# A change to a kernel

A Trainium2 kernel in raw Bass. Each change is traced through the code before it is run; then its result is given, and at the end why.

## The inputs

From the reference program:

~~~python
D_MODEL = 1024
BATCH = 1
SEQ = 2048
DEPTH = 1
CTX_LEN = 256
GRID_W = 64
RMS_EPS = 1e-6
ROPE_BASE = 10000.0
GDN_HEADS = 4
GDN_DK = 128
GDN_DV = 128
GDN_QK_W = GDN_HEADS * GDN_DK
GDN_V_W = GDN_HEADS * GDN_DV
CONV_W = 5
CHUNK = 64
N_DIR = 2
FNET_GROUPS = 4
FNET_GROUP_CH = 64
FNET_W = FNET_GROUPS * FNET_GROUP_CH
NA_HEADS = 4
NA_DH = 64
NA_W = NA_HEADS * NA_DH
WIN_R = 8
WIN_C = 16
N_BRANCH = 3
N_EXPERTS = 16
EC_CAPACITY_FACTOR = 2
D_EXPERT = 1024
IN_SPLITS = (GDN_QK_W, GDN_QK_W, GDN_V_W, GDN_V_W, N_DIR * GDN_HEADS, N_DIR * GDN_HEADS,
             FNET_W, NA_W, NA_W, NA_W, N_BRANCH * D_MODEL)
N_IN = sum(IN_SPLITS)
kernel_name = 'hybrid_gdn_fnet_natten_ec_moe_dit'
_drawn_inputs = setup_inputs
def setup_inputs(seed: int = 0) -> dict:
    key = jax.random.key(seed)
    ks = jax.random.split(key, 26)
    f32 = jnp.float32
    L, D = DEPTH, D_MODEL
    nrm = lambda k, shape, s: jax.random.normal(k, shape, f32) * s
    dt = jnp.exp(jax.random.uniform(ks[11], (L, N_DIR, GDN_HEADS), f32, math.log(1e-3), math.log(1e-1)))
    return {
        'x': nrm(ks[0], (BATCH, SEQ, D), 1.0),
        'c': nrm(ks[1], (BATCH, D), 1.0),
        'ctx': nrm(ks[2], (BATCH, CTX_LEN, D), 1.0),
        'c_ctx': nrm(ks[3], (D,), 1.0),
        'w_mod': nrm(ks[4], (L, D, 6 * D), 0.5 * D ** -0.5),
        'b_mod': nrm(ks[5], (L, 6 * D), 0.01),
        'norm1_w': 1.0 + nrm(ks[6], (L, D), 0.1),
        'norm2_w': 1.0 + nrm(ks[7], (L, D), 0.1),
        'w_in': nrm(ks[8], (L, D, N_IN), D ** -0.5),
        'conv_w': nrm(ks[9], (L, CONV_W, 2 * GDN_QK_W + GDN_V_W), CONV_W ** -0.5),
        'a_log': jnp.log(jax.random.uniform(ks[10], (L, N_DIR, GDN_HEADS), f32, 1.0, 16.0)),
        'dt_bias': dt + jnp.log(-jnp.expm1(-dt)),
        'gdn_norm_w': 1.0 + nrm(ks[12], (L, GDN_DV), 0.1),
        'na_qn_w': 1.0 + nrm(ks[13], (L, NA_DH), 0.1),
        'na_kn_w': 1.0 + nrm(ks[14], (L, NA_DH), 0.1),
        'na_rpb': nrm(ks[15], (L, NA_HEADS, 2 * WIN_R - 1, 2 * WIN_C - 1), 0.1),
        'w_br_a': nrm(ks[16], (L, GDN_V_W, D), GDN_V_W ** -0.5),
        'w_br_b': nrm(ks[17], (L, FNET_W, D), FNET_W ** -0.5),
        'w_br_c': nrm(ks[18], (L, NA_W, D), NA_W ** -0.5),
        'w_out': nrm(ks[19], (L, D, D), D ** -0.5),
        'w_router': nrm(ks[20], (L, D, N_EXPERTS), D ** -0.5),
        'w_e_gate': nrm(ks[21], (L, N_EXPERTS, D, D_EXPERT), D ** -0.5),
        'w_e_up': nrm(ks[22], (L, N_EXPERTS, D, D_EXPERT), D ** -0.5),
        'w_e_down': nrm(ks[23], (L, N_EXPERTS, D_EXPERT, D), D_EXPERT ** -0.5),
    }
def setup_inputs(seed=0):
    import zlib
    import numpy as np
    out = dict(_drawn_inputs(seed))
    spreads = {}
    factors = {'ctx': 4.319,
     'b_mod': 6.684,
     'norm2_w': 3.073,
     'a_log': 4.632,
     'gdn_norm_w': 5.456,
     'na_qn_w': 8.0,
     'na_kn_w': 8.0,
     'na_rpb': 8.0}
    for name, (base, spread) in spreads.items():
        noise = np.random.default_rng([zlib.crc32(name.encode()), seed]).standard_normal(out[name].shape)
        drawn = base * np.exp(spread * noise) if base else spread * noise
        out[name] = __import__('jax').numpy.asarray(drawn.astype(out[name].dtype))
    for name, factor in factors.items():
        out[name] = (out[name] * factor).astype(out[name].dtype)
    return out
~~~

## The kernel

This version passes the check below. Parts that the changes do not touch are left out, as marked.

~~~python
from collections import namedtuple
from contextlib import ExitStack
import numpy as np
import concourse.bass as bass
from concourse import mybir
F32 = mybir.dt.float32
U32 = mybir.dt.uint32
I32 = mybir.dt.int32
F32R = mybir.dt.float32r
ACT = mybir.ActivationFunctionType
ALU = mybir.AluOpType
AX_X = mybir.AxisListType.X
P = 128
D = 1024
KD = D // P
CTX = 256
SEQ = 2048
T = CTX + SEQ
NT = T // P
CT = CTX // P
LT = SEQ // P
POS = NT + CT
EPS = 1e-6
H = 4
DK = 128
CONV = 5
PAD = CONV // 2
CONVW = T + 3 * PAD
CONVO = CONVW - 2 * PAD
GRID = 64
WR, WC = 8, 16
ROWS = SEQ // GRID
DH = 64
HP = 2
FN = 256
E = 16
CAP = 2 * SEQ // E
FE = 1024
NF = FE // P
NW = 3 * NF
RAW, CUT = NW // 2, NF
LEAD = CUT - 1
BLOCKS = [(0, CTX)] + [(CTX + 512 * b, 512) for b in range(4)]
NEG = -1e30
C_ID, C_ONE, C_BLK, C_ROT = 0, P, 2 * P, 3 * P
C_DIR = 4 * P
N_DIRT = 2
C_LEV = C_DIR + 2 * N_DIRT * P
N_LEV = 7
C_WIN = C_LEV + 2 * N_LEV * P
C_FLIP = C_WIN + GRID
C_W = C_FLIP + P
F_C4 = 0
F_N1 = F_C4 + FN
F_TW = F_N1 + 3 * P
F_K2 = F_TW + 2 * (SEQ // P)
F_W = F_K2 + 2 * P
K_SAME, K_PRE, K_BLK = 0, P, 2 * P
K_FOLD = 3 * P
K_SPR = K_FOLD + E // 2
# ... lines 61 to 67 stand in the diff
    def done(self, ins):
        self.n += 1
        return ins.then_inc(self.sem, 1)
    def settle(self):
        self.eng.wait_ge(self.sem, self.start + self.n)
def hold(eng, sem):
    eng.sem_inc(sem, 1)
def sbuf(nc, c, name, shape, dt=F32):
    return c.enter_context(nc.sbuf_tensor("sb_" + name, shape, dt))
def psum(nc, c, name, shape=(P, 512), dt=F32):
    return c.enter_context(nc.psum_tensor(name, list(shape), dt))
def sems(nc, c, prefix, names):
    made = {n: nc.alloc_semaphore(prefix + "_" + n) for n in names.split()}
    def clear():
        nc.clear_and_free_semaphores(list(made.values()))
        nc.all_engine_barrier()
    c.callback(clear)
    return namedtuple("Semaphores", list(made))(**made)
BANKS = 3
NB = len(BLOCKS)
TG = [(j, min(4, NT - j)) for j in range(0, NT, 4)]
NG = len(TG)
NROT = NB - 1
def before(b):
    if b >= BANKS:
        return b - BANKS, 0
    return max(x for x in range(NB) if x % BANKS == b), 1
def windows(eng, window):
    for kind in range(3):
        window((0, kind), (0, kind - 1) if kind > 0 else None, (0, kind - 2) if kind > 1 else None)
    with eng.Fori(1, H) as h:
        for kind in range(3):
            window((h, kind), (h - (kind == 0), (kind + 2) % 3), (h - (kind < 2), (kind + 1) % 3))
    window(None, (H - 1, 2), (H - 1, 1))
    window(None, None, (H - 1, 2))
def delta_inputs(nc, g, consts, eps):
    with ExitStack() as c:
        w = g.ring
        raw = sbuf(nc, c, "raw", [P, 3, CONVW])
        cv = sbuf(nc, c, "cv", [P, CONVO])
        sl = sbuf(nc, c, "sl", [P, 3, T])
        tt = sbuf(nc, c, "turned", [P, NT, P])
        rs = sbuf(nc, c, "rsb", [P, T])
        rope = sbuf(nc, c, "ropeb", [P, 2, SEQ])
        tmp = sbuf(nc, c, "tmp", [P, 512])
        cw = sbuf(nc, c, "cw", [P, H, 3, CONV])
        cc = sbuf(nc, c, "cc", [P, KD, 2])
        cs = sbuf(nc, c, "cs", [P, KD, 2])
        bcol = sbuf(nc, c, "bcol", [P, 2 * KD])
        n1 = sbuf(nc, c, "n1", [P, KD])
        wrow = sbuf(nc, c, "wrow", [P, 2, 512])
        acc = sbuf(nc, c, "acc", [P, 2, 512])
        flat_sl, flat_tt = sl[:].rearrange("p a t -> p (a t)"), tt[:].rearrange("p n c -> p (n c)")
        wcol = [flat_sl[:, i * 2 * D:(i + 1) * 2 * D] for i in range(3)] + [flat_tt[:, 0:2 * D], rs[:, 0:2 * D]]
        SLOTS = len(wcol)
        sqr = rope[:].rearrange("p a t -> p (a t)").rearrange("p (u k t) -> p u k t", u=2, k=4)
# ... lines 124 to 128 left out
        s = sems(nc, c, "di", "w0 w1 w2 tab zero conv proj rawp cdone silu sq sum root rec nrm perm mul rot tr trc stq stk stv stt "
# ... lines 130 to 138 left out
        nrs = acc
# ... lines 140 to 143 left out
        with nc.Block() as block:
            @block.sync
            def _(sp):
# ... lines 147 to 165 left out
                sp.dma_start(cw[:], g.conv_w).then_inc(s.tab, 16)
                sp.dma_start(consts[:, C_DIR:C_W], g.consts[:, C_DIR:C_W]).then_inc(s.rest, 16)
                sp.wait_ge(s.nsumh, 2 * NB)
                sp.dma_start(rope[:], g.rope).then_inc(s.tab, 16)
# ... lines 170 to 192 left out
            def _(pool):
# ... lines 194 to 202 left out
                def row_part(i):
                    k, j = i % KD, i // KD
                    dst = acc[:, j % 2]
# ... lines 206 to 243 left out
            def _(pe):
# ... lines 245 to 266 left out
                def sums(h, kind):
                    r = 2 * h + kind
                    pe.wait_ge(s.sq, r + 1)
                    for b, (t0, wd) in enumerate(BLOCKS):
                        wait(pe, s.root, NB * r + max(b - 1, 0))
                        nc.tensor.matmul(pn[:, b % 2, 0:wd], g.ones, cv[:, t0:t0 + wd], start=True, stop=True).then_inc(s.sum, 1)
                def transpose(h, kind):
# ... lines 274 to 278 left out
                    for j, (n0, cnt) in enumerate(TG):
                        wait(pe, s.trc, NG * m + max(j - 1, 0))
                        for i in range(cnt):
# ... lines 282 to 349 left out
            def _(act):
# ... lines 351 to 384 left out
                def activate(h, kind):
# ... lines 386 to 394 left out
                    if kind < 2:
                        own.settle()
                        nc.scalar.activation(cv[:, 0:T], sl[:, kind], ACT.Square).then_inc(s.sq, 1)
                def logs(h, kind):
                    r = 2 * h + kind
                    wait(act, s.nrm, r)
                    for b, (t0, wd) in enumerate(BLOCKS):
                        act.wait_ge(s.sum, NB * r + b + 1)
# ... lines 403 to 407 left out
                def copy_turned(h, kind):
                    m = 2 * h + kind - 1
                    wait(act, s.stt, 32 * m)
                    for j, (n0, cnt) in enumerate(TG):
                        act.wait_ge(s.tr, NG * m + j + 1)
                        nc.scalar.activation(tt[:, n0:n0 + cnt], pt[:, j % 2, 0:cnt * P], ACT.Copy).then_inc(s.trc, 1)
# ... lines 414 to 464 left out
            def _(dve):
# ... lines 466 to 473 left out
                own.done(nc.vector.tensor_tensor(g.mod1[:, 0], pcol[:, 0:KD], bcol[:, 0:KD, None].broadcast_to([P, KD, 2]), ALU.add))
                own.done(nc.vector.tensor_tensor(g.mod1[:, 1], pcol[:, KD:], bcol[:, KD:, None].broadcast_to([P, KD, 2]), ALU.add))
                own.settle()
                own.done(nc.vector.scalar_tensor_tensor(g.mod1[:, 1], g.mod1[:, 1], 1.0, n1[:, :, None].broadcast_to([P, KD, 2]),
                                                        ALU.add, ALU.mult))
                own.settle()
                for b, (t0, wd) in enumerate(BLOCKS):
                    which = 1 if b == 0 else 0
                    dve.wait_ge(s.nrs, b + 1)
                    for j in range(2):
                        part = g.hT[:, j * KH:(j + 1) * KH, t0:t0 + wd]
                        nc.vector.tensor_tensor(part, part, nrs[:, b % 2, None, 0:wd].broadcast_to([P, KH, wd]), ALU.mult).then_inc(s.nmul, 1)
# ... lines 486 to 489 left out
                dve.wait_ge(s.tab, 32)
                def convolve(h, kind, taps):
                    t = 3 * h + kind
                    if 0 in taps:
                        dve.wait_ge(s.rawp, NB * (t + 2))
                        wait(dve, s.silu, 2 * t)
                        if kind == 1:
                            dve.wait_ge(s.sum, NB * (2 * h + 1))
                        if kind == 2:
                            dve.wait_ge(s.sum, NB * (2 * h + 2))
# ... lines 500 to 511 left out
                def rotate(h, kind, b):
# ... lines 513 to 520 left out
                    own.settle()
# ... lines 522 to 539 left out
def mixer(nc, g):
# ... lines 541 to 591 left out
    with ExitStack() as c:
# ... lines 593 to 603 left out
        sm = sems(nc, c, "mi", "wt blk blkc ev evc z0 z1 tok vcp acp sq sum root rec nrm v")
        sd = sems(nc, c, "de", "par ea ay beta own sum ex gh tr row st")
# ... lines 606 to 613 left out
        x, y, t, acc, bet = (area[:, n * NT * 8:(n + 1) * NT * 8].rearrange("p (n h) -> p n h", h=8) for n in range(5))
# ... lines 615 to 621 left out
        v1 = zb[:].rearrange("p a t -> p (a t)")[:, 0:(LT - 1) * 2 * P].rearrange("p (n c) -> p n c", c=2 * P)
# ... lines 623 to 643 left out
        with nc.Block() as block:
            @block.sync
            def _(sp):
# ... lines 647 to 652 left out
                sp.dma_start(g.skew_d, rpad[:, None, :].broadcast_to([H * 15, GRID, 127])).then_inc(sa.sk, 16)
# ... lines 654 to 696 left out
            def _(pool):
# ... lines 698 to 709 left out
                def body(i, k):
# ... lines 711 to 714 left out
                    nc.gpsimd.tensor_tensor(qb[:, k % 2].rearrange("p (a t) -> p a t", a=2),
                                            g.qn[:, k % 2, bass.ds(at, GRID)][:, None, :].broadcast_to([P, 2, GRID]),
# ... lines 717 to 720 left out
            def _(pe):
# ... lines 722 to 736 left out
                def norm_sum(i):
# ... lines 738 to 740 left out
                    nc.tensor.matmul(pn[:, 0:wd], g.blk, sq[:, i % 2, 0:wd], start=True, stop=True).then_inc(sm.sum, 1)
                def decay_sums():
# ... lines 743 to 748 left out
                    last.then_inc(sd.sum, 1)
# ... lines 750 to 892 left out
            def _(act):
                a = nc.scalar.activation
                act.sem_inc(sm.ev, NL)
                def root(i):
                    wd = NORM[i][0].shape[-1]
                    act.wait_ge(sm.sum, i + 1)
                    wait(act, sm.nrm, i - 1)
                    a(rs[:, i % 2, 0:wd], pn[:, 0:wd], ACT.Sqrt, bias=g.eps[:, 0:1], scale=1.0 / DH).then_inc(sm.root, 1)
                def square(i, sem, done):
# ... lines 902 to 904 left out
                    wait(act, sm.sum, i - 1)
# ... lines 906 to 918 left out
                def exps(i, k):
# ... lines 920 to 923 left out
                    a(pb[:, u], sb[:, u], ACT.Exp, bias=mx[:, u, 1:2], accum_out=mx[:, u, 2:3]).then_inc(sa.ex, 1)
# ... lines 925 to 969 left out
                for n, (_, dst, ctx) in enumerate(REST, NZ):
                    for b in blocks(ctx):
# ... lines 972 to 985 left out
                        if (n, b) == (NZ, 3):
                            act.wait_ge(sd.sum, 1)
# ... lines 988 to 1019 left out
            def _(dve):
# ... lines 1021 to 1023 left out
                def decays():
# ... lines 1025 to 1027 left out
                    own.done(v.tensor_tensor(x, g.ab[:, :, 0:8], par[:, 1:2].broadcast_to([P, NT, 8]), ALU.add))
                    own.settle()
# ... lines 1030 to 1032 left out
                    own.settle()
                    own.done(v.tensor_scalar(t, y, 2.0, None, ALU.add))
                    own.settle()
                    own.done(v.reciprocal(t, t))
                    own.settle()
                    own.done(v.tensor_tensor(y, y, t, ALU.mult))
                    own.settle()
                    own.done(v.tensor_tensor(t, y, y, ALU.mult))
                    terms = 8
                    own.settle()
                    own.done(v.tensor_scalar(acc, t, 2.0 / (2 * terms + 1), 2.0 / (2 * terms - 1), ALU.mult, ALU.add))
                    for m in range(terms - 2, -1, -1):
                        own.settle()
                        own.done(v.tensor_tensor(acc, acc, t, ALU.mult))
                        own.settle()
                        own.done(v.tensor_scalar(acc, acc, 2.0 / (2 * m + 1), None, ALU.add))
                    own.settle()
                    own.done(v.tensor_tensor(acc, acc, y, ALU.mult))
                    own.settle()
                    own.done(v.tensor_tensor(x, x, acc, ALU.add))
                    own.settle()
                    dve.wait_ge(sd.ea, 1)
                    for d in range(2):
                        own.done(v.scalar_tensor_tensor(gdf[:, d, 0:NT], x[:, :, d * H:(d + 1) * H], -1.0,
                                                        par[:, 0:1, d * H:(d + 1) * H].broadcast_to([P, NT, H]), ALU.mult, ALU.mult))
                    own.settle()
# ... lines 1059 to 1062 left out
                    own.settle()
# ... lines 1064 to 1066 left out
                    own.settle()
                    dve.wait_ge(sd.ex, 4)
                    own.done(v.tensor_tensor(g.esb, g.esb, g.beta, ALU.mult))
                    own.settle()
# ... lines 1071 to 1077 left out
                def twiddle(q):
# ... lines 1079 to 1081 left out
                    tw = [f[:, 2 * q:2 * q + 2, None].broadcast_to([P, 2, FN]) for f in (twc, tws)]
# ... lines 1083 to 1119 left out
                for q in range(CH):
                    twiddle(q)
                    if q == CH // 2:
                        dve.wait_ge(sa.bt0, 64)
                        for hp in range(HP):
                            v.tensor_tensor(bt[:, hp], bt[:, hp], g.window[:, None, :].broadcast_to([P, 15, GRID]), ALU.add).then_inc(sa.pad, 1)
# ... lines 1126 to 1134 left out
def delta_rule(nc, g):
# ... lines 1136 to 1142 left out
    with ExitStack() as c:
# ... lines 1144 to 1152 left out
        after = sbuf(nc, c, "after", [P, 2, P], F32R)
        bank = [[psum(nc, c, f"dr{d}{b}", (P, H, P)) for b in "abcd"] for d in range(2)]
        names = ("ld0 ld1 gt mat exp sb dq kk mt qkp qkr qkv t0 me u0 vt pb pe pc vu t5 t5e um ke kg qg "
                 "ks r vp vn op su sup oe st0 st1 z aft held").split()
# ... lines 1157 to 1161 left out
        def heads(mask):
            return mask[:, None, :].broadcast_to([P, H, P])
# ... lines 1164 to 1184 left out
        with nc.Block() as block:
# ... lines 1186 to 1189 left out
            def col(t, d, at):
                return t[:, d, bass.ds(at, 1)].rearrange("p a h -> p (a h)")[:, :, None].broadcast_to([P, H, P])
# ... lines 1192 to 1223 left out
            def _(pool):
# ... lines 1225 to 1231 left out
                def renew(d, n, u):
                    q = s[d]
                    pool.wait_ge(q.vp, n + 1)
                    hold(pool, q.held)
# ... lines 1236 to 1259 left out
            def _(act):
# ... lines 1261 to 1276 left out
                def partial(d, n, lev):
                    q, (A, B, C_, D_) = s[d], bank[d]
                    act.wait_ge(q.pb, NL * n + lev)
                    wait(act, q.pc, NL * n + lev - 1)
                    a(pm[d][:, 0:H * HALF], flat(A)[:, 0:H * HALF], ACT.Copy).then_inc(q.pe, 1)
                def turned(d, n):
                    q, (A, B, C_, D_) = s[d], bank[d]
                    act.wait_ge(q.t5, n + 1)
                    act.wait_ge(q.pc, NL * n + NL - 1)
# ... lines 1286 to 1333 left out
            def _(pe):
# ... lines 1335 to 1353 left out
                def second(d, n, u, lev):
# ... lines 1355 to 1365 left out
                    last.then_inc(q.pc, 1)
# ... lines 1367 to 1490 left out
            def _(dve):
# ... lines 1492 to 1496 left out
                def mask(d, lev):
                    return g.level(1 - d, lev)[:, None, :].broadcast_to([P, H, P]).bitcast(U32)
                def update(d, n, u, lev):
                    q, (A, B, C_, D_) = s[d], bank[d]
                    dve.wait_ge(q.pc, NL * n + lev)
                    hold(dve, q.held)
# ... lines 1503 to 1516 left out
                def begin(d, n, u):
# ... lines 1518 to 1520 left out
                    hold(dve, q.held)
# ... lines 1522 to 1578 left out
def merge(nc, g):
# ... lines 1580 to 1585 left out
    with ExitStack() as c:
# ... lines 1587 to 1600 left out
        s = sems(nc, c, "me", "cst ldo ldh w0 w1 w2 w3 wh wl hh hl oh ol osum sq sum root inv rec oa gate sig br prod add y y0 y1 held")
# ... lines 1602 to 1619 left out
        def tiles(eng, b, more, tile):
# ... lines 1621 to 1625 left out
            for u in range(2):
                tile(b * KD + KD - 2 + u, u, False, u if more else None, not more and u == 1)
        with nc.Block() as block:
# ... lines 1629 to 1642 left out
            def _(pool):
# ... lines 1644 to 1655 left out
                def stores(b, tiles=KD // 2):
                    t0 = b * 512 if isinstance(b, int) else nc.gpsimd.snap(b * 512)
                    with nc.gpsimd.Fori(0, tiles) as jj:
                        for u in range(2):
                            j = nc.gpsimd.snap(jj * 2 + u)
                            pool.wait_ge(s.y, b * KD + jj * 2 + u + 1)
                            hold(pool, s.held)
# ... lines 1663 to 1674 left out
                with nc.gpsimd.Fori(0, NBK - 1) as b:
                    ahead = nc.gpsimd.snap(b + 1)
                    pool.wait_ge(s.oa, b + 1 + HEADS0)
                    hold(pool, s.held)
                    load_delta(ahead)
                    pool.wait_ge(s.ol, KD * (b + 1))
                    hold(pool, s.held)
# ... lines 1682 to 1693 left out
            def _(pe):
                def sums(b, heads):
# ... lines 1696 to 1698 left out
                    for h in heads:
# ... lines 1700 to 1702 left out
                        nc.tensor.matmul(pn[h % 2][:], g.ones, squares_first[h] if first else squares[:, h], start=True, stop=True).then_inc(s.sum, 1)
# ... lines 1704 to 1713 left out
                def block(b, more):
# ... lines 1715 to 1736 left out
                    tiles(nc.tensor, b, more, tile)
                blocks(nc.tensor, block)
            @block.scalar
            def _(act):
# ... lines 1741 to 1749 left out
                def root(b, heads):
                    for h in heads:
                        act.wait_ge(s.sum, H * b + h + 1)
# ... lines 1753 to 1773 left out
                def block(b, more):
# ... lines 1775 to 1794 left out
                    tiles(nc.scalar, b, more, tile)
# ... lines 1796 to 1808 left out
            def _(dve):
# ... lines 1810 to 1848 left out
                def block(b, more):
# ... lines 1850 to 1875 left out
                    tiles(nc.vector, b, more, tile)
# ... lines 1877 to 1884 left out
def project_out(nc, g):
    with ExitStack() as c:
# ... lines 1887 to 1900 left out
        pl = psum(nc, c, "plp")
        s = sems(nc, c, "po", "cst rt wh wl y0 y1 yh yl x0 x1 out half x1d ssq sr h2a h2 tr trc lg lgc st0 st1 held")
        s_ld, s_x, s_st = [s.y0, s.y1], [s.x0, s.x1], [s.st0, s.st1]
        def steps(eng, step):
            for u in range(2):
                step(u, u, True)
            with eng.Fori(1, LT // 2 - 1) as i:
                for u in range(2):
                    step(2 * i + u, u, True)
            for u in range(2):
                step(LT - 2 + u, u, u == 0)
        def first(t):
            return isinstance(t, int) and t == 0
        with nc.Block() as block:
            @block.sync
            def _(sp):
# ... lines 1917 to 1929 left out
                with nc.sync.Fori(1, LT // 2 - 1) as i:
# ... lines 1931 to 1934 left out
                for u in range(2):
                    load_x(LT - 2 + u, u)
            @block.gpsimd
            def _(pool):
                with nc.gpsimd.Fori(0, LT // 2) as i:
                    for u in range(2):
                        at = nc.gpsimd.snap(i * 2 * P + u * P)
                        pool.wait_ge(s.h2, 2 * i + u + 1)
                        hold(pool, s.held)
                        pool.dma_start(g.out[bass.ds(at, P)], xt[:, u]).then_inc(s_st[u], 16)
                        pool.dma_start(g.h2_d[bass.ds(at, P), 0:D], h2[:, u]).then_inc(s_st[u], 16)
                for u in range(2):
                    pool.wait_ge(s_st[u], 16 * LT)
            @block.tensor
            def _(pe):
# ... lines 1950 to 1969 left out
                def route(t):
# ... lines 1971 to 1974 left out
                    for k in range(KD):
                        last = nc.tensor.matmul(pl[:, 0:E], h2T[:, k], wr[:, k], start=(k == 0), stop=(k == KD - 1))
                    last.then_inc(s.lg, 1)
                def step(t, u, more):
# ... lines 1979 to 1984 left out
                steps(nc.tensor, step)
                route(LT - 2)
                turn(LT - 1, (LT - 1) % 2)
                route(LT - 1)
            @block.scalar
            def _(act):
# ... lines 1991 to 1995 left out
                def spread(t, u):
                    act.wait_ge(s.x1d, t + 1)
                    a(h2[:, u], xt[:, u], ACT.Square, accum_out=st[:, 0:1]).then_inc(s.ssq, 1)
# ... lines 1999 to 2001 left out
                def logits(t):
                    at = t if isinstance(t, int) else nc.scalar.snap(t)
                    act.wait_ge(s.lg, t + 1)
                    a(g.logits[:, bass.ds(at, 1)].rearrange("p a e -> p (a e)"), pl[:, 0:E], ACT.Copy).then_inc(s.lgc, 1)
# ... lines 2006 to 2010 left out
                def step(t, u, more):
                    if first(t):
                        for k in range(KD):
                            a(wh[k], wo[k], ACT.Copy).then_inc(s.wh, 1)
                        high(t + 1, 1 - u)
                        return
                    spread(t - 1, 1 - u)
                    if more:
                        high(t + 1, 1 - u)
                    if not isinstance(t, int) or t > 1:
                        logits(t - 2)
                    turned(t - 1)
                high(0, 0)
                steps(nc.scalar, step)
                spread(LT - 1, (LT - 1) % 2)
                logits(LT - 2)
                turned(LT - 1)
                logits(LT - 1)
            @block.vector
            def _(dve):
                v = nc.vector
                def low(t, u):
                    dve.wait_ge(s.yh, t + 1)
                    v.tensor_tensor(yl[:, u], y[:, u], yh[:, u], ALU.subtract).then_inc(s.yl, 1)
                def residual(t, u):
                    dve.wait_ge(s_x[u], 8 * (t - u) + 16)
                    wait(dve, s.tr, 2 * t - 2)
                    for half in range(2):
                        cols = slice(half * 512, (half + 1) * 512)
                        dve.wait_ge(s.out, 2 * t + half + 1)
                        v.tensor_tensor(h2[:, u, cols], po[u][half][:], rows[:, 0, cols], ALU.mult).then_inc(s.half, 1)
                    dve.wait_ge(s.half, 2 * t + 2)
                    v.tensor_tensor(xt[:, u], xt[:, u], h2[:, u], ALU.add).then_inc(s.x1d, 1)
                def norm(t, u):
                    dve.wait_ge(s.sr, t + 1)
                    v.reciprocal(st[:, 1:2], st[:, 1:2]).then_inc(s.h2a, 1)
                    dve.wait_ge(s.h2a, 2 * t + 1)
                    v.scalar_tensor_tensor(h2[:, u], xt[:, u], st[:, 1:2], rows[:, 2], ALU.mult, ALU.mult).then_inc(s.h2a, 1)
                    dve.wait_ge(s.h2a, 2 * t + 2)
                    v.tensor_tensor(h2[:, u], h2[:, u], rows[:, 1], ALU.add).then_inc(s.h2, 1)
                def step(t, u, more):
                    if not first(t):
                        residual(t - 1, 1 - u)
                    if first(t):
                        for k in range(KD):
                            dve.wait_ge(s.wh, k + 1)
                            v.tensor_tensor(wl[k], wo[k], wh[k], ALU.subtract).then_inc(s.wl, 1)
                        low(t + 1, 1 - u)
                        dve.wait_ge(s.cst, 16)
                    else:
                        norm(t - 1, 1 - u)
                        if more:
                            low(t + 1, 1 - u)
                low(0, 0)
                steps(nc.vector, step)
                residual(LT - 1, (LT - 1) % 2)
                norm(LT - 1, (LT - 1) % 2)
def choose(nc, g):
# ... lines 2069 to 2075 stand in the diff
        tab = sbuf(nc, c, "ctab", [P, K_W])
# ... lines 2077 to 2084 stand in the diff
        named = sbuf(nc, c, "c_named", [P, 2, HT, 2, P])
        kept = sbuf(nc, c, "c_kept", [P, 2, P])
        part = sbuf(nc, c, "c_part", [P, 2, SUB])
        wide = sbuf(nc, c, "c_wide", [P, 2, HE, SUB])
        QS = [(h, j) for h in range(2) for j in (0, HT // 2)]
        ps = psum(nc, c, "aff_ps")
        pc = psum(nc, c, "cnt_ps")
        pl = psum(nc, c, "lim_ps")
        pt = psum(nc, c, "slot_ps")
        po = [psum(nc, c, f"pick_ps{n}") for n in range(2)]
        pf = psum(nc, c, "end_ps")
        same_e, earlier, block, fold, spread, his, los, toks = (
            tab[:, at:at + n] for at, n in ((K_SAME, P), (K_PRE, P), (K_BLK, P), (K_FOLD, HE), (K_SPR, SUB), (K_HI, SUB), (K_LO, SUB), (K_TOK, LT)))
        s = sems(nc, c, "ch", "tab high own ex aff tr trc acc cnt cut tally lim sum off slot turned lohi hi lo st wt pick keep wide end mg")
        with nc.Block() as blk:
            @blk.sync
            def _(sp):
                sp.dma_start(tab[:], g.ctab).then_inc(s.tab, 16)
                sp.dma_start(g.gt2, g.rows_d[:, 3]).then_inc(g.ew.gt, 16)
                for n in range(RAW):
                    sp.dma_start(g.we[:, n], g.w_ex[0, n]).then_inc(g.ew[n], 16)
                sp.wait_ge(s.aff, 2)
                for h in range(2):
                    sp.dma_start(g.h2_d[:, D:D + E].rearrange("(j h p) e -> p h j e", h=2, p=P)[:, h],
                                 lg2[:, h].rearrange("p (j e) -> p j e", e=E)).then_inc(s.st, 16)
                sp.wait_ge(s.st, 32)
            @blk.gpsimd
            def _(pool):
                for n in range(LEAD):
                    pool.wait_ge(s.high, n + 1)
                    nc.gpsimd.tensor_tensor(g.wel[:, n], g.we[:, n], g.weh[:, n], ALU.subtract)
            @blk.scalar
            def _(act):
                act.wait_ge(s.own, 2)
                nc.scalar.activation(g.logits, g.logits, ACT.Exp).then_inc(s.ex, 1)
                act.wait_ge(s.tr, 1)
                nc.scalar.activation(aff[:], ps[:, 0:2 * P], ACT.Copy).then_inc(s.trc, 1)
                for n in range(LEAD):
                    act.wait_ge(g.ew[n], 16)
                    nc.scalar.activation(g.weh[:, n], g.we[:, n], ACT.Copy).then_inc(s.high, 1)
                for q, (h, j0) in enumerate(QS):
                    act.wait_ge(s.lo, q + 1)
                    for j in range(j0, j0 + HT // 2):
                        nc.scalar.activation(named[:, h, j].rearrange("p u x -> p (u x)"), at_lo[:, h, j * E:(j + 1) * E].rearrange("p e l -> p (e l)"),
                                             ACT.Copy, scale=toks[:, 2 * j + h:2 * j + h + 1]).then_inc(s.wt, 1)
            @blk.tensor
            def _(pe):
                pe.wait_ge(s.aff, 2)
                for h in range(2):
# ... lines 2134 to 2147 stand in the diff
                last.then_inc(s.turned, 1)
                for q, (h, j0) in enumerate(QS):
                    pe.wait_ge(s.hi, q + 1)
                    for j in range(j0, j0 + HT // 2):
                        pe.wait_ge(s.wt, HT * h + j + 1)
                        for u in range(2):
                            last = nc.tensor.matmul(po[u][:, 0:P], at_hi[:, h, j * E + u * HE:j * E + (u + 1) * HE].rearrange("p e i -> p (e i)"),
                                                    named[:, h, j, u], start=(h == 0 and j == 0), stop=(h == 1 and j == HT - 1))
                last.then_inc(s.pick, 1)
                pe.wait_ge(s.wide, 1)
                for x in range(2):
                    last = nc.tensor.matmul(pf[:, x * SUB:(x + 1) * SUB], wide[:, x].rearrange("p i l -> p (i l)"), spread, start=True, stop=True)
                last.then_inc(s.end, 1)
            @blk.vector
            def _(dve):
                v = nc.vector
                own = Steps(dve, s.own)
                lg = g.logits
                over = red[:, :, None].broadcast_to([P, LT, E])
                own.done(v.tensor_reduce(red[:], lg, AX_X, ALU.max))
                own.settle()
                own.done(v.tensor_tensor(lg, lg, over, ALU.subtract))
                dve.wait_ge(s.ex, 1)
                own.done(v.tensor_reduce(red[:], lg, AX_X, ALU.add))
                own.settle()
                own.done(v.reciprocal(red[:], red[:]))
                own.settle()
                for h in range(2):
# ... lines 2176 to 2197 stand in the diff
                own.done(v.tensor_scalar(lim[:, 0:1], pl[:, 0:1], -1.0, float(CAP), ALU.mult, ALU.add))
# ... lines 2199 to 2205 stand in the diff
                own.done(v.tensor_copy(lim[:, 1:2], pl[:, 1:2]))
                own.settle()
                v.scalar_tensor_tensor(run[:], run[:], lim[:, 1:2], more[:], ALU.add, ALU.mult).then_inc(s.slot, 1)
                dve.wait_ge(s.turned, 1)
                flat = slot[:].rearrange("p h x -> p (h x)")
                v.tensor_scalar(flat, pt[:, 0:2 * P], -1.0, None, ALU.add).then_inc(s.lohi, 1)
                dve.wait_ge(s.lohi, 1)
                v.tensor_scalar(hi[:].rearrange("p h x -> p (h x)"), flat, 0x1F0, None, ALU.bitwise_and).then_inc(s.lohi, 1)
                v.tensor_scalar(lo[:].rearrange("p h x -> p (h x)"), flat, SUB - 1, None, ALU.bitwise_and).then_inc(s.lohi, 1)
                dve.wait_ge(s.lohi, 3)
                for h, j0 in QS:
                    at = slice(j0 * E, (j0 + HT // 2) * E)
                    n = HT // 2 * E
                    v.tensor_tensor(at_lo[:, h, at], lo[:, h, at][:, :, None].broadcast_to([P, n, SUB]),
                                    los[:, None, :].broadcast_to([P, n, SUB]), ALU.is_equal).then_inc(s.lo, 1)
                    v.tensor_tensor(at_hi[:, h, at], hi[:, h, at][:, :, None].broadcast_to([P, n, SUB]),
                                    his[:, None, :].broadcast_to([P, n, SUB]), ALU.is_equal).then_inc(s.hi, 1)
                dve.wait_ge(s.pick, 1)
                for u in range(2):
                    v.tensor_tensor(kept[:, u], po[u][:, 0:P], block, ALU.mult).then_inc(s.keep, 1)
                dve.wait_ge(s.keep, 2)
                own = Steps(dve, s.mg)
                own.done(v.tensor_reduce(part[:], kept[:].rearrange("p u (e l) -> p u l e", l=SUB), AX_X, ALU.add))
                own.settle()
                v.tensor_tensor(wide[:], part[:][:, :, None, :].broadcast_to([P, 2, HE, SUB]),
                                fold[:, None, :, None].broadcast_to([P, 2, HE, SUB]), ALU.mult).then_inc(s.wide, 1)
                dve.wait_ge(s.end, 1)
                for u in range(2):
                    own.done(v.tensor_copy(g.top_idx[:, :, u * HE:(u + 1) * HE], pf[:, u * SUB:(u + 1) * SUB].rearrange("p (a e) -> p a e", a=NS)))
                own.settle()
def experts(nc, g):
    HALF = CAP // P
    TURN = 5
    with ExitStack() as c:
        w, wh, wl, gt2 = g.we, g.weh, g.wel, g.gt2
        ti = sbuf(nc, c, "ti", [P, 2, HALF], U32)
        ta = sbuf(nc, c, "ta", [P, 2, HALF])
        xe = sbuf(nc, c, "xe", [P, HALF, D + E])
        xe_parts = sbuf(nc, c, "xe_parts", [P, 2, KD, 2, CAP], F32R)
        xh, xl = (xe_parts[:, :, :, part] for part in range(2))
        hid = sbuf(nc, c, "hid", [P, 2, CAP])
        hh, hl = (sbuf(nc, c, n, [P, NF, CAP], F32R) for n in ("hid_high", "hid_low"))
        sg, su = (sbuf(nc, c, n, [P, 2, CAP]) for n in ("sge", "sue"))
        yb = sbuf(nc, c, "ybe", [P, HALF, D])
        pg = [psum(nc, c, f"eg{n}") for n in range(2)]
        pu = [psum(nc, c, f"eu{n}") for n in range(2)]
        py = [[psum(nc, c, f"ey{a}{n}") for n in range(2)] for a in range(HALF)]
        s = sems(nc, c, "ex", "pick weight ga0 ga1 tr xh xl used front wh wl gsum usum sig hid hh hl yb sc0 sc1 held")
        s_w = list(g.ew[0:RAW])
        s_ga, s_sc = [s.ga0, s.ga1], [s.sc0, s.sc1]
        with nc.Block() as block:
            @block.sync
            def _(sp):
                def load(e, n):
                    sp.wait_ge(s.wl, NW * e + n - RAW + 1)
# ... lines 2261 to 2268 left out
            def _(pool):
                def gather(e, u):
# ... lines 2271 to 2273 left out
                    hold(pool, s.held)
# ... lines 2275 to 2277 left out
                def scatter(e, u, others, last_one=False):
                    pool.wait_ge(s_sc[1 - u], others)
                    for a in range(HALF):
                        if last_one or a == 0:
                            pool.wait_ge(s.yb, 4 * e + (2 * a + 2 if last_one else 4))
                            hold(pool, s.held)
# ... lines 2284 to 2300 left out
            def _(pe):
# ... lines 2302 to 2310 left out
                def expert(e, u, last_one):
                    pe.wait_ge(s.xl, 4 * e + 4)
                    for f in range(NF):
                        for n, bank, free in ((2 * f, pg[f % 2], s.gsum), (2 * f + 1, pu[f % 2], s.usum)):
                            pe.wait_ge(s.wl, NW * e + n + 1)
                            pe.wait_ge(free, NF * e + f + 1)
                            for k in range(KD):
                                high, low = (x[:, n % CUT, k * P:(k + 1) * P] for x in (wh, wl))
                                both = xe_parts[:, u, k].rearrange("p a t -> p (a t)")
                                if k > 0:
                                    nc.tensor.matmul(bank[:, 0:CAP], low, xh[:, u, k], start=False, stop=False)
                                last = nc.tensor.matmul(bank[:], high, both, start=(k == 0), stop=(k == KD - 1))
                                if k == 0:
                                    nc.tensor.matmul(bank[:, 0:CAP], low, xh[:, u, k], start=False, stop=False)
# ... lines 2325 to 2457 left out
def shape_tables():
    i = np.arange(P)
    t = np.zeros((P, C_W), np.float32)
    t[:, C_ID:C_ID + P] = np.eye(P)
    t[:, C_FLIP:C_FLIP + P] = np.eye(P)[::-1]
    t[:, C_ONE:C_ONE + P] = 1.0
    t[:, C_BLK:C_BLK + P] = (i[:, None] // DH) == (i[None, :] // DH)
    nf = DK // 4
    for half in range(2):
        for f in range(nf):
            a, b = half * 2 * nf + f, half * 2 * nf + nf + f
            t[b, C_ROT + a] = -1.0
            t[a, C_ROT + b] = 1.0
    l, m = i[:, None], i[None, :]
    for d in range(2):
        before, after = (l <= m, l > m) if d == 0 else (l >= m, l < m)
        at = C_DIR + d * N_DIRT * P
        t[:, at:at + P] = before
        t[:, at + P:at + 2 * P] = after
        for lev in range(N_LEV):
            size = 1 << lev
            pair = (l // (2 * size)) == (m // (2 * size))
            up, low = (l // size) % 2 == 1, (m // size) % 2 == 0
            mask = pair & up & low if d == 0 else pair & ~up & ~low
            at = C_LEV + (d * N_LEV + lev) * P
            t[:, at:at + P] = mask
    start = np.clip(np.arange(GRID) - WC // 2, 0, GRID - WC)
    j, col = i[:, None] % GRID, np.arange(GRID)[None, :]
    t[:, C_WIN:C_WIN + GRID] = np.where((col >= start[j]) & (col < start[j] + WC), 0.0, NEG)
    f = np.zeros((P, F_W), np.float64)
    same = (l // 64) == (m // 64)
    ang = 2 * np.pi * ((l % 64) * (m % 64) % 64) / 64
    f[:, F_C4:F_C4 + P] = same * np.cos(ang) / np.sqrt(SEQ * 64)
    f[:, F_C4 + P:F_C4 + 2 * P] = same * np.sin(ang) / np.sqrt(SEQ * 64)
    ang = 2 * np.pi * (l * m % P) / P
    for n, table in enumerate((np.cos(ang), np.sin(ang), -np.sin(ang))):
        f[:, F_N1 + n * P:F_N1 + (n + 1) * P] = table
    n2 = SEQ // P
    ang = 2 * np.pi * (i[:, None] * np.arange(n2)[None, :]) / SEQ
    f[:, F_TW:F_TW + n2], f[:, F_TW + n2:F_TW + 2 * n2] = np.cos(ang), np.sin(ang)
    lo = P // n2
    ang = 2 * np.pi * ((l // lo) * (m // lo) % n2) / n2
    same = (l % lo) == (m % lo)
    f[:, F_K2:F_K2 + P], f[:, F_K2 + P:F_K2 + 2 * P] = same * np.cos(ang), -1.0 * same * np.sin(ang)
    tok = np.arange(SEQ)
    inv = 10000.0 ** (-np.arange(nf) / nf)
    where = np.stack([tok // GRID, tok % GRID])
    ang = where[:, None, :] * inv[None, :, None]
    ang = np.repeat(ang[:, None], 2, axis=1).reshape(P, SEQ)
    rope = np.stack([np.cos(ang), np.sin(ang)], axis=1).astype(np.float32)
    k = np.zeros((P, K_W), np.float32)
    row, col = i[:, None], i[None, :]
    k[:, K_SAME:K_SAME + P] = (row % E) == (col % E)
    k[:, K_PRE:K_PRE + P] = ((row % E) == (col % E)) & (row // E < col // E)
    k[:, K_BLK:K_BLK + P] = (row // 16) == (col // 16)
    k[:, K_FOLD:K_FOLD + E // 2] = (row % (E // 2)) == np.arange(E // 2)[None, :]
    pair = np.arange(16)[None, :]
# ... lines 2515 to 2520 stand in the diff
                for n in ("w_e_gate", "w_e_up"))
    down = i["w_e_down"][0].reshape(E, FE // P, P, D)
    first = np.concatenate([gate, up], axis=2).reshape(E, 2 * FE // P, P, D)
    return np.concatenate([first, down], axis=1)
def layouts(i):
    tokens = np.concatenate([i["ctx"][0], i["x"][0]], axis=0)
    def col(v):
        return v.reshape(-1, P).T
    def tiles(m):
        return m.reshape(KD, P, -1, P).transpose(2, 1, 0, 3)
    w_in = i["w_in"][0]
    cuts = np.cumsum([0, 512, 512, 512, 512, 8, 8, 256, 256, 256, 256, 3 * D])
    part = [w_in[:, a:b] for a, b in zip(cuts[:-1], cuts[1:])]
    q, k, v, z, a, b, u, qn, kn, vn, gr = part
    wm, bm = i["w_mod"][0], i["b_mod"][0]
    out = {
        "xT": tokens.T.reshape(KD, P, T).transpose(1, 0, 2),
        "x": i["x"][0],
        "cc": np.stack([col(i["c"][0]), col(i["c_ctx"])], axis=-1),
        "w_mod_col": wm[:, :2 * D].reshape(KD, P, 2 * D).transpose(1, 0, 2),
        "w_mod_row": wm[:, 2 * D:].reshape(KD, P, 2, 2 * D).transpose(2, 0, 1, 3).reshape(2 * KD, P, 2 * D),
        "b_mod_col": col(bm[:2 * D]),
        "b_mod_row": bm[2 * D:],
        "norm1": col(i["norm1_w"][0]),
        "norm2": i["norm2_w"][0],
        "w_ch": tiles(np.concatenate([q, k, v, z, qn, kn, u], axis=1)),
        "w_tok": np.concatenate([vn, a, b], axis=1).reshape(KD, P, -1).transpose(1, 0, 2),
        "conv_w": i["conv_w"][0].reshape(CONV, 3, H, P).transpose(3, 2, 1, 0),
        "na_norm": np.stack([np.tile(i["na_qn_w"][0], 2), np.tile(i["na_kn_w"][0], 2)], axis=-1),
        "gdn_norm": i["gdn_norm_w"][0].reshape(P, 1),
        "w_gates": tiles(gr).reshape(3, KD, P, KD, P).transpose(1, 2, 0, 3, 4),
        "w_br": tiles(np.concatenate([i["w_br_a"][0], i["w_br_b"][0], i["w_br_c"][0]], axis=0)),
        "w_out": i["w_out"][0].reshape(KD, P, D).transpose(1, 0, 2),
        "w_router": i["w_router"][0].reshape(KD, P, E).transpose(1, 0, 2),
        "w_ex": expert_chunks(i),
        "rpb": i["na_rpb"][0].reshape(H * 15, 31),
        "a_log": i["a_log"][0].reshape(-1),
        "dt_bias": i["dt_bias"][0].reshape(-1),
    }
    out.update(shape_tables())
    return {n: np.ascontiguousarray(a) for n, a in out.items()}
def shared(tensors):
    class Shared(namedtuple("Tensors", list(tensors))):
        pass
    return Shared(**tensors)
SCRATCH = {
    "rows_d": (P, 4, D),
    "rowp_d": (P, 4 * D),
    "h_d": (P, KD, T),
    "q_d": (POS, P, H, P), "k_d": (POS, P, H, P), "kt_d": (POS, P, H, P), "vt_d": (POS, P, H, P),
    "z_d": (H, P, SEQ),
    "h2_d": (SEQ, D + E),
    "skew_d": (H * 15, GRID, 127),
    "oc_d": (2 * P, SEQ),
    "z2_d": (2, P, SEQ // P, FN),
# ... lines 2576 to 2580 left out
def program(nc, g, stages=99):
    with ExitStack() as c:
# ... lines 2583 to 2589 left out
        g.level = lambda d, lev: consts[:, C_LEV + (d * N_LEV + lev) * P:C_LEV + (d * N_LEV + lev + 1) * P]
# ... lines 2591 to 2607 left out
        g.logits = g.ab[:, 0:LT]
        g.top_idx = sbuf(nc, c, "top_idx", [P, CAP // P, E], U32)[:]
# ... lines 2610 to 2630 left out
def kernel(**inputs):
# ... lines 2632 to 2634 left out
    arrays = {"in_" + n: a for n, a in layouts({n: np.asarray(a) for n, a in inputs.items()}).items()}
# ... lines 2636 to 2641 left out
    return r.results[0]["out"].reshape(1, SEQ, D)
~~~

## The check

Each version is built for the chip and then run in the instruction-level simulator with its race detector on. The run must end, and the outputs must be finite and agree with the reference within bounds. A version can fail by a data race, a semaphore race, a deadlock, NaN or inf, wrong values, a read of memory that it has not written, or a refusal by the build. The simulator fills memory that was never written with NaN and refuses most reads of bytes that still belong to an earlier tile.

## Change 1, to the kernel above

~~~diff
--- before.py
+++ after.py
@@ -61,7 +61,8 @@
 K_HI = K_SPR + 16
 K_LO = K_HI + 16
 K_TOK = K_LO + 16
-K_W = K_TOK + LT
+K_STEP = K_TOK + LT
+K_W = K_STEP + 45
 class Steps:
     def __init__(self, eng, sem, start=0):
         self.eng, self.sem, self.start, self.n = eng, sem, start, 0
@@ -2069,7 +2070,8 @@
     HT = LT // 2
     NS = CAP // P
     SUB = 16
-    TOP = 29
+    ROUNDS = 15
+    LV = 3
     HE = E // 2
     with ExitStack() as c:
         lg2 = sbuf(nc, c, "lg2", [P, 2, HT * E])
@@ -2077,8 +2079,12 @@
         red = sbuf(nc, c, "redc", [P, LT])
         aff = sbuf(nc, c, "aff", [P, 2 * P])
         more, same, run = (sbuf(nc, c, n, [P, 2 * P]) for n in ("c_more", "c_same", "c_run"))
-        cand, drop = (sbuf(nc, c, n, [P, 1], I32) for n in ("c_cand", "c_drop"))
-        tall = sbuf(nc, c, "c_tall", [P, 4])
+        base, gain = (sbuf(nc, c, n, [P, 1], I32) for n in ("c_base", "c_gain"))
+        cand = sbuf(nc, c, "c_cand", [P, LV], I32)
+        steps = sbuf(nc, c, "c_steps", [P, ROUNDS, LV], I32)
+        passed = sbuf(nc, c, "c_passed", [P, 1])
+        held = sbuf(nc, c, "c_held", [P, LV])
+        tall = sbuf(nc, c, "c_tall", [P, LV + 3])
         lim = sbuf(nc, c, "c_lim", [P, 2])
         slot, lo, hi = (sbuf(nc, c, n, [P, 2, P], I32) for n in ("c_slot", "c_lo", "c_hi"))
         at_hi, at_lo = (sbuf(nc, c, n, [P, 2, P, SUB]) for n in ("c_at_hi", "c_at_lo"))
@@ -2134,14 +2140,14 @@
                     last = nc.tensor.transpose(ps[:, h * P:(h + 1) * P], lg2[:, h], g.ident)
                 last.then_inc(s.tr, 1)
                 pe.wait_ge(s.tab, 16)
-                for i in range(TOP + 1):
-                    pe.wait_ge(s.acc, i + 1)
-                    nc.tensor.matmul(pc[:, 0:1], same_e, tall[:, 0:1], start=True, stop=True).then_inc(s.cnt, 1)
+                for i in range(ROUNDS):
+                    pe.wait_ge(s.acc, LV * (i + 1))
+                    nc.tensor.matmul(pc[:, 0:LV], same_e, tall[:, 0:LV], start=True, stop=True).then_inc(s.cnt, 1)
                 pe.wait_ge(s.tally, 2)
-                nc.tensor.matmul(pl[:, 0:1], same_e, tall[:, 1:2], start=True, stop=False)
-                nc.tensor.matmul(pl[:, 0:1], earlier, tall[:, 2:3], start=False, stop=True).then_inc(s.lim, 1)
+                nc.tensor.matmul(pl[:, 0:1], same_e, tall[:, LV + 0:LV + 1], start=True, stop=False)
+                nc.tensor.matmul(pl[:, 0:1], earlier, tall[:, LV + 1:LV + 2], start=False, stop=True).then_inc(s.lim, 1)
                 pe.wait_ge(s.sum, 1)
-                nc.tensor.matmul(pl[:, 1:2], earlier, tall[:, 3:4], start=True, stop=True).then_inc(s.off, 1)
+                nc.tensor.matmul(pl[:, 1:2], earlier, tall[:, LV + 2:LV + 3], start=True, stop=True).then_inc(s.off, 1)
                 pe.wait_ge(s.slot, 1)
                 for h in range(2):
                     last = nc.tensor.transpose(pt[:, h * P:(h + 1) * P], run[:, h * P:(h + 1) * P], g.ident)
@@ -2176,22 +2182,27 @@
                     v.tensor_tensor(lg2[:, h].rearrange("p (j e) -> p j e", e=E), lg.rearrange("p (j h) e -> p h j e", h=2)[:, h],
                                     over.rearrange("p (j h) e -> p h j e", h=2)[:, h], ALU.mult).then_inc(s.aff, 1)
                 own = Steps(dve, s.cut)
-                own.done(v.memset(cand[:], 1 << TOP))
+                own.done(v.memset(base[:], 0))
+                dve.wait_ge(s.tab, 16)
+                own.done(v.tensor_copy(steps[:].rearrange("p r n -> p (r n)"), tab[:, K_STEP:K_STEP + ROUNDS * LV]))
                 own.settle()
                 dve.wait_ge(s.trc, 1)
-                level = cand[:].bitcast(F32)
-                for i in range(TOP + 1):
-                    v.tensor_scalar(more[:], aff[:], level, 0.0, ALU.is_ge, ALU.add, accum_out=tall[:, 0:1]).then_inc(s.acc, 1)
+                levels = cand[:].bitcast(F32)
+                for i in range(ROUNDS):
+                    own.done(v.tensor_tensor(cand[:], steps[:, i], base[:].broadcast_to([P, LV]), ALU.bitwise_or))
+                    own.settle()
+                    for n in range(LV):
+                        v.tensor_scalar(more[:], aff[:], levels[:, n:n + 1], 0.0, ALU.is_ge, ALU.add, accum_out=tall[:, n:n + 1]).then_inc(s.acc, 1)
                     dve.wait_ge(s.cnt, i + 1)
-                    own.done(v.tensor_scalar(drop[:], pc[:, 0:1], float(CAP), float(1 << (TOP - i)), ALU.is_lt, ALU.mult))
+                    own.done(v.tensor_scalar(held[:], pc[:, 0:LV], float(CAP), 0.0, ALU.is_ge, ALU.add, accum_out=passed[:]))
                     own.settle()
-                    if i < TOP:
-                        own.done(v.scalar_tensor_tensor(cand[:], cand[:], 1 << (TOP - 1 - i), drop[:], ALU.bitwise_or, ALU.bitwise_xor))
-                    else:
-                        own.done(v.tensor_tensor(cand[:], cand[:], drop[:], ALU.bitwise_xor))
+                    own.done(v.tensor_scalar(gain[:], passed[:], float(1 << (2 * (ROUNDS - 1 - i))), None, ALU.mult))
                     own.settle()
-                v.tensor_scalar(more[:], aff[:], level, 0.0, ALU.is_gt, ALU.add, accum_out=tall[:, 1:2]).then_inc(s.tally, 1)
-                v.tensor_scalar(same[:], aff[:], level, 0.0, ALU.is_equal, ALU.add, accum_out=tall[:, 2:3]).then_inc(s.tally, 1)
+                    own.done(v.tensor_tensor(base[:], base[:], gain[:], ALU.bitwise_or))
+                    own.settle()
+                level = base[:].bitcast(F32)
+                v.tensor_scalar(more[:], aff[:], level, 0.0, ALU.is_gt, ALU.add, accum_out=tall[:, LV + 0:LV + 1]).then_inc(s.tally, 1)
+                v.tensor_scalar(same[:], aff[:], level, 0.0, ALU.is_equal, ALU.add, accum_out=tall[:, LV + 1:LV + 2]).then_inc(s.tally, 1)
                 dve.wait_ge(s.tally, 2)
                 own.done(v.tensor_tensor_scan(run[:], same[:], same[:], 0.0, ALU.add, ALU.max))
                 dve.wait_ge(s.lim, 1)
@@ -2199,7 +2210,7 @@
                 own.settle()
                 own.done(v.scalar_tensor_tensor(same[:], run[:], lim[:, 0:1], same[:], ALU.is_le, ALU.mult))
                 own.settle()
-                v.scalar_tensor_tensor(more[:], same[:], 1.0, more[:], ALU.mult, ALU.add, accum_out=tall[:, 3:4]).then_inc(s.sum, 1)
+                v.scalar_tensor_tensor(more[:], same[:], 1.0, more[:], ALU.mult, ALU.add, accum_out=tall[:, LV + 2:LV + 3]).then_inc(s.sum, 1)
                 dve.wait_ge(s.sum, 1)
                 own.done(v.tensor_tensor_scan(run[:], more[:], more[:], 0.0, ALU.add, ALU.max))
                 dve.wait_ge(s.off, 1)
@@ -2515,6 +2526,7 @@
     k[:, K_SPR:K_SPR + 16] = ((row // 16) == pair % (E // 2)) & ((row // 8) % 2 == pair // (E // 2))
     k[:, K_HI:K_HI + 16], k[:, K_LO:K_LO + 16] = 16 * np.arange(16), np.arange(16)
     k[:, K_TOK:K_TOK + LT] = i[:, None] + P * np.arange(LT)[None, :]
+    k[:, K_STEP:K_STEP + 45] = (np.arange(1, 4)[None, :] * 4.0 ** np.arange(14, -1, -1)[:, None]).reshape(-1)
     return {"consts": t, "rope": rope, "ftab": f.astype(np.float32), "ctab": k}
 def expert_chunks(i):
     gate, up = (i[n][0].reshape(E, KD, P, FE // P, P).transpose(0, 3, 2, 1, 4).reshape(E, FE // P, 1, P, D)
~~~

### Trace

1. The hunks in order.
 - Constants: `K_STEP = K_TOK + LT`, `K_W = K_STEP + 45`. This widens the host table `ctab` and the SBUF tile `ctab` by 45 fp32 columns.
 - `choose` constants: `TOP = 29` goes; `ROUNDS = 15` and `LV = 3` come.
 - Buffers: `cand` grows to [P, 3] I32. `drop` goes. `base`, `gain`, `steps`, `passed` and `held` are new. `tall` grows from 4 to 6 columns.
 - PE: 15 count matmuls of 3 columns into `pc`, each after `s.acc` reaches 3(i+1). Later `tall` columns move to 3, 4, 5.
 - DVE: the bisection becomes a search over two bits per round, using `s.cut`, `s.acc`, `s.cnt`, `s.tally`.
 - DVE: the `s.sum` instruction writes `tall` column 5.
 - Host: `k[:, K_STEP:K_STEP + 45]` is filled.

2. Table contents. `(np.arange(1, 4)[None, :] * 4.0 ** np.arange(14, -1, -1)[:, None]).reshape(-1)` has shape [15, 3] and flattens row by row. Entry 3r+n is (n+1)·4^(14−r). Row 0 is 2^28, 2·2^28, 3·2^28; row 7 is 4^7 = 16384, 32768, 49152; row 14 is 1, 2, 3. Each is a small integer times a power of two, so it is exact in fp32. The host array is built with `np.zeros((P, K_W), np.float32)`, so it widens by the same name. `steps[:].rearrange("p r n -> p (r n)")` matches that order with 15·3 = 45. The conversion to I32 is exact too, the largest value being 805306368, below 2^31.

3. Are the table bytes there when DVE reads them? SP issues `sp.dma_start(tab[:], g.ctab).then_inc(s.tab, 16)`, and DVE now has `dve.wait_ge(s.tab, 16)` before the copy. It is the only printed increment of `ch`'s `tab`, so 16 means that whole transfer landed. The Trainium skill's DMA page says the full count of 16 is what signals landed data. Closed by that wait.

4. First writes of the other new tiles. `base` is set by `v.memset(base[:], 0)`, and `steps` by the copy. Both are counted on `s.cut` (values 1 and 2), and `own.settle()` waits for 2. `cand` is written by the first OR. `held` and `passed` are written together by the instruction with `accum_out=passed[:]`; `gain` is written before its OR. No tile is read before its write, and each read has a settle in front.

5. Round 0 by hand. The OR is cut 3 and the settle waits for 3. `cand` = 0x10000000, 0x20000000, 0x30000000. Three `tensor_scalar` instructions compare `aff` with `levels[:, n:n+1]` and write `tall` columns 0, 1, 2; `s.acc` reaches 3. PE waits `LV * (0 + 1)` = 3 and writes `pc[:, 0:3]`; `s.cnt` = 1. DVE waits for 1, counts the passed levels (cut 4), multiplies by 2^28 (cut 5), ORs into `base` (cut 6), each followed by a settle. Round 7 starts at cut 2+28 = 30 and PE waits for acc 24. Round 14 ends with cut 62, acc 45, cnt 15. PE's last count wait is 45, so the two loops match. No other printed wait uses `s.cut`.

6. Is the search still the same number? Before, bits 29 down to 0 were tested one at a time: 30 bits. Now 15 rounds of two bits cover bits 29..28 down to 1..0. At round i `base` has no bit at or below the pair, so OR acts as addition. Counts of `aff >= level` fall as the level rises, so the number of levels with count at least 256 is exactly the digit, 0 to 3. `gain` = digit·4^(14−i), with `1 << (2 * (ROUNDS - 1 - i))`: 2^28 at i=0, 2^14 at i=7, 1 at i=14. The result is the greatest 30-bit pattern whose count is at least `CAP`, as before. All patterns lie below 0x40000000, so none is NaN or inf, and 1.0 is 0x3F800000, inside the range.

7. Arithmetic of bits. The Vector page states fp32 compute with exact integers only below 2^24, so does the OR lose low bits of `base`? Both OR instructions take I32 inputs and give I32 output with a bitwise operation; the Trainium skill's page on DVE operands says that bit-vector mode passes raw bits. The multiply acts only on `passed`, which is 0 to 3, times a power of two: exact. `base[:].broadcast_to([P, LV])` reads one element with step 0 in the free dimension, still one partition step. Closed.

8. Legality of the counting instruction. `v.tensor_scalar(held[:], pc[:, 0:LV], float(CAP), 0.0, ALU.is_ge, ALU.add, accum_out=passed[:])` has a single PSUM tensor input, fp32 SBUF output and fp32 accumulator. The accumulator adds three zeros and ones. The matmul's moving operand is [128, 3] fp32 and its output is 12 bytes per partition in one bank. Each call has `start=True, stop=True`, so nothing old accumulates.

9. Reuse across PE and DVE. Can PE overwrite `pc` while DVE reads it? Round 1's matmul needs acc 6, whose increments follow the settle after `held`. Can DVE overwrite `tall[:, 0:3]` while PE reads? Round 1's writes come after `dve.wait_ge(s.cnt, 1)`. `cand` is rewritten after the same wait, which needs all three compares complete. Closed both ways.

10. Neighbours inside a round. The three compares all write `more[:]`, 256 fp32 columns, with no wait between them; formerly a `s.cnt` wait stood between successive writes. Is this write after write a race? No instruction reads those three results, and all three are on one engine with one shape and one start partition. The PSUM page says that VectorE's queue is strict FIFO, and the Vector page says that the next op does not start until the pipe empties. That page's warning is about a later op reading an earlier op's output. Here the later op reads only `aff` and `cand`, settled earlier, and writes a different `tall` column. So elements of the later stream follow those of the earlier one. How the checker treats such pairs is not shown; this remains the residual doubt. The final `more` write, used as data, comes after `s.cnt` reaches 15, so it is ordered behind all 45.

11. After the loop. `level = base[:].bitcast(F32)` reads a settled tile. The tallies write `tall` columns 3 and 4; PE waits `s.tally` 2 and reads `LV + 0` and `LV + 1`. The `s.sum` instruction writes column 5, and PE reads `LV + 2:LV + 3` after `s.sum` 1. `tall` has 6 columns, so all fit. The old `cand`/`drop` reads are all gone from the printed block.

12. Waits on other engines. The new `s.tab` wait on DVE depends only on SP's first DMA, which waits for nothing in this block. PE reaches its count loop after `s.tr`, which needs only `s.aff`. ACT's `s.trc` needs `s.tr`. No cycle appears. The space growth is about 400 bytes per partition, and the total cannot be formed from the printed lines.

13. Weighing. Counts, columns, bit widths and cross-engine reuse all close. The riskiest new access is the repeated write of `more[:]` in one round; it is covered by the engine's in-order streams, with `dve.wait_ge(s.cnt, i + 1)` closing the round before any reuse as data. If that pair were reported, the first failure would be a data race. The forecast is that the version passes.

Verdict before the run: it passes the check (chance of passing: 77 in 100).

### Result

The version failed with a data race.

~~~text
RaceCondition: Single-core race (core 0)
WRITE(sb_c_more) without proper synchronization with prior op WRITE(sb_c_more) which is DVE instruction #1898, but this WRITE is only synchronized with DVE instructions through #1897.
Prior Instruction I-13994 : DVE TensorScalarPtr wait:S[ch_cut]>=3 out=[dt.float32@sb_c_more_set:[[256, 128], [1, 256]], dt.float32@sb_c_tall_set:[[6, 128], [1, 1]]] in=[dt.float32@sb_aff_set:[[256, 128], [1, 256]], dt.float32@sb_c_cand_set:[[3, 128], [1, 1]], 0] op0=AluOpType.is_ge reverse0=False op1=AluOpType.add reverse1=False apply_transpose=False is_tensor_scalar_addr=False is_scalar_tensor_tensor=False is_tensor_tensor_scan=False negate_second_output=False  update:S[ch_acc]++1
Current Instruction I-13995 : DVE TensorScalarPtr out=[dt.float32@sb_c_more_set:[[256, 128], [1, 256]], dt.float32@sb_c_tall_set+1:[[6, 128], [1, 1]]] in=[dt.float32@sb_aff_set:[[256, 128], [1, 256]], dt.float32@sb_c_cand_set+1:[[3, 128], [1, 1]], 0] op0=AluOpType.is_ge reverse0=False op1=AluOpType.add reverse1=False apply_transpose=False is_tensor_scalar_addr=False is_scalar_tensor_tensor=False is_tensor_tensor_scan=False negate_second_output=False  update:S[ch_acc]++1
~~~

## Trying a fix

Step 10 named this pair and wrongly dismissed it: I-13994 and I-13995 both write sb_c_more, tall columns 0 and 1, in round 0. The second synchronizes only through #1897, not #1898; queue order does not satisfy the check. Waiting on `s.acc` at `LV * i + n` orders each successor.

~~~diff
--- before.py
+++ after.py
@@ -2193,4 +2193,6 @@
                     own.settle()
                     for n in range(LV):
+                        if n > 0:
+                            dve.wait_ge(s.acc, LV * i + n)
                         v.tensor_scalar(more[:], aff[:], levels[:, n:n + 1], 0.0, ALU.is_ge, ALU.add, accum_out=tall[:, n:n + 1]).then_inc(s.acc, 1)
                     dve.wait_ge(s.cnt, i + 1)
~~~

Round 0 waits for 1 and 2 before compares 1 and 2; round 14 waits for 43 and 44. Each count is reached by the preceding compare, so no deadlock arises and no counted increment can be overtaken. The `s.cnt` wait still closes each round. No tile grows. The remaining risk is a later fault in the digit arithmetic or conversions that the first race hid; the traced values make it small. Chance of passing: 91 in 100.

The patched version passed the check.

The run confirms that the two waits added to each round clear the reported race and that no second fault stood behind it under this check; the patched version was not run on a chip. The patch cures the fault: each compare now starts after the write of `more[:]` before it has completed. It keeps the two-bit search whole.

## Why change 1 failed

The rule, taken from the message, is that two DVE writes of the same bytes need between them a wait that covers the first write, or an explicit drain, even when nobody reads its result. It does not reach PE's accumulation chains: the matmuls into `pl[:, 0:E]` over `k` in `route` write the same bytes with no wait between them, and the kernel passes. Before the change, `dve.wait_ge(s.cnt, i + 1)` stood between successive writes of `more[:]`; PE increments `s.cnt` only after its wait on `s.acc`, so that wait covered the write.

The overlapped result is never read before later, ordered writes replace it. Even if the writes landed out of order, no used value would change, so on the code only the checker objects. A chip run: not run.

The trace in hindsight. Step 10 went wrong. It found the exact pair and noted that "formerly a `s.cnt` wait stood between successive writes". It then argued that the pair was ordered, from strict FIFO and from the statement that the next op does not start until the pipe empties, and left only the checker's treatment as a residual doubt. The same Vector page says that this drain is not a data-visibility fence, and it speaks of next ops that start earlier when not held. The step read the page's measured warning correctly as one about reads after writes, but a warning about one kind of pair is no licence for another.

The printed code showed the convention: around this loop, DVE instructions whose outputs are used or overwritten are followed by `own.settle()` or another wait before that happens.

Step 10's remark that no result of those compares is read holds, but it bears on harm, not on ordering. Step 13 repeated the false closure by counting in-order streams as cover. The counts in step 5 stand, but its sentence "No other printed wait uses `s.cut`" is false: until `own` is rebound to `s.mg`, the `own.settle()` calls after the loop wait on `s.cut` too. The first of them waits for 64, after the scan and the write of `lim[:, 0:1]`. This does no harm, since the same `Steps` object keeps the count.

To carry over. When one instruction per round becomes several with no wait between them, check every output of each, including a scratch result kept only for its accumulator: under this checker, two DVE writes of the same bytes with neither a wait that covers the first nor an explicit drain between them are a data race even if nobody reads them.
